# A change to a kernel

A Trainium2 kernel in raw Bass. Each change is traced through the code before it is run; then its result is given, and at the end why.

## The inputs

From the reference program:

~~~python
D_MODEL = 1024
BATCH = 1
SEQ = 256
DEPTH = 2
DEC_BATCH = 8
DEC_SEQ = 1
PAST_LEN = 1024
PAGE_SIZE = 128
N_A_LAYERS = DEPTH // 2
N_B_LAYERS = DEPTH - N_A_LAYERS
CHUNK = 128
D_SGU = 2 * D_MODEL
SGU_GROUPS = 8
SGU_GROUP_DIM = D_SGU // SGU_GROUPS
N_HEADS = 16
QK_NOPE_DIM = 128
QK_ROPE_DIM = 64
V_HEAD_DIM = 128
Q_LORA_RANK = 384
KV_LORA_RANK = 256
ROPE_THETA = 10000.0
D_FF = -(-8 * D_MODEL // (3 * 256)) * 256
ATTN_SCALE = (QK_NOPE_DIM + QK_ROPE_DIM) ** -0.5
EPS = 1e-6
Q_BLOCK = 128
kernel_name = "yoco_chunk_sgu_mla_decoder_step"
_drawn_inputs = setup_inputs
def setup_inputs(seed: int = 0) -> dict:
    key = jax.random.key(seed)
    ks = jax.random.split(key, 26)
    f32 = jnp.float32
    def w(k, shape, fan_in):
        return jax.random.normal(k, shape, f32) * fan_in ** -0.5
    def gain(k, shape):
        return 1.0 + 0.05 * jax.random.normal(k, shape, f32)
    n_pages = PAST_LEN // PAGE_SIZE
    n_used = DEC_BATCH * n_pages
    n_phys = n_used + max(1, n_used // 4)
    perm = jax.random.permutation(ks[3], n_phys)[:n_used]
    page_table = perm.reshape(DEC_BATCH, n_pages).astype(jnp.int32)
    return {
        "x_prompt": jax.random.normal(ks[0], (BATCH, SEQ, D_MODEL), f32),
        "x_sample": jax.random.normal(ks[1], (DEC_BATCH, DEC_SEQ, D_MODEL), f32),
        "cache_kv_latent": jax.random.normal(ks[2], (n_phys, PAGE_SIZE, KV_LORA_RANK), f32),
        "cache_k_rope": jax.random.normal(ks[4], (n_phys, PAGE_SIZE, QK_ROPE_DIM), f32),
        "page_table": page_table,
        "norm_mix": gain(ks[5], (DEPTH, D_MODEL)),
        "sgu_w_in": w(ks[6], (N_A_LAYERS, D_MODEL, 2 * D_SGU), D_MODEL),
        "sgu_v_norm": gain(ks[7], (N_A_LAYERS, D_SGU)),
        "sgu_w_s": 0.5 * w(ks[8], (N_A_LAYERS, SGU_GROUPS, CHUNK, CHUNK), CHUNK),
        "sgu_b_s": 1.0 + 0.1 * jax.random.normal(ks[9], (N_A_LAYERS, SGU_GROUPS, CHUNK), f32),
        "sgu_w_out": w(ks[10], (N_A_LAYERS, D_SGU, D_MODEL), D_SGU),
        "norm_ffn": gain(ks[11], (DEPTH, D_MODEL)),
        "ffn_w_in": w(ks[12], (DEPTH, D_MODEL, 2 * D_FF), D_MODEL),
        "ffn_w_out": w(ks[13], (DEPTH, D_FF, D_MODEL), D_FF),
        "kv_norm": gain(ks[14], (D_MODEL,)),
        "w_dkv": w(ks[15], (D_MODEL, KV_LORA_RANK + QK_ROPE_DIM), D_MODEL),
        "kv_latent_norm": gain(ks[16], (KV_LORA_RANK,)),
        "w_uk": w(ks[17], (KV_LORA_RANK, N_HEADS, QK_NOPE_DIM), KV_LORA_RANK),
        "w_uv": w(ks[18], (KV_LORA_RANK, N_HEADS, V_HEAD_DIM), KV_LORA_RANK),
        "w_dq": w(ks[19], (N_B_LAYERS, D_MODEL, Q_LORA_RANK), D_MODEL),
        "q_norm": gain(ks[20], (N_B_LAYERS, Q_LORA_RANK)),
        "w_uq": w(ks[21], (N_B_LAYERS, Q_LORA_RANK, N_HEADS * (QK_NOPE_DIM + QK_ROPE_DIM)), Q_LORA_RANK),
        "w_o": w(ks[22], (N_B_LAYERS, N_HEADS * V_HEAD_DIM, D_MODEL), N_HEADS * V_HEAD_DIM),
        "final_norm": gain(ks[23], (D_MODEL,)),
    }
def setup_inputs(seed=0):
    import zlib
    import numpy as np
    out = dict(_drawn_inputs(seed))
    spreads = {}
    factors = {'q_norm': 8.0}
    for name, (base, spread) in spreads.items():
        noise = np.random.default_rng([zlib.crc32(name.encode()), seed]).standard_normal(out[name].shape)
        drawn = base * np.exp(spread * noise) if base else spread * noise
        out[name] = __import__('jax').numpy.asarray(drawn.astype(out[name].dtype))
    for name, factor in factors.items():
        out[name] = (out[name] * factor).astype(out[name].dtype)
    return out
~~~

## The kernel

This version passes the check below. Parts that the changes do not touch are left out, as marked.

~~~python
from contextlib import ExitStack
import numpy as np
import concourse.bass as bass
from concourse import mybir
F32 = mybir.dt.float32
F32R = mybir.dt.float32r
I32 = mybir.dt.int32
ACT = mybir.ActivationFunctionType
ALU = mybir.AluOpType
AX = mybir.AxisListType.X
P = 128
D = 1024
NP_, NS = 256, 8
T = NP_ + NS
# ... lines 15 to 20 left out
H = 16
PAIRS = H // 2
# ... lines 23 to 44 left out
for _name, _chunks, _slabs in (("v", KS, KS), ("u", KS, KS), ("so", KD, 2 * KD), ("fi0", 0, 2 * KF),
                               ("fo0", KD, FO * KD), ("dq", KQ, KQ), ("kv", 3, 3), ("qa", 0, 3 * PAIRS * KQ // BLK), ("pr", 0, PAIRS),
# ... lines 47 to 57 left out
def wait(eng, sem, c, i=0, k=0):
    if isinstance(i, int):
        if c + k * i > 0:
            eng.wait_ge(sem, c + k * i)
    else:
        eng.wait_ge(sem, i * k + c if k else c)
def build(nc, xT, w_stream, w_uv, gains, v_gain, lat_gain, q_gain, wsT, ws00_in, bs, cosT, sinT, w_ukT, pages, table,
          y_out, c_out, kr_out, v_out):
    with ExitStack() as ctx:
        def sb(name, shape, dt=F32, c=ctx):
            return c.enter_context(nc.sbuf_tensor(name, shape, dt))
        def sem(name):
            return ctx.enter_context(nc.semaphore(name))
        ps = ctx.enter_context(nc.psum_tensor("ps", [P, 8, 512], F32))
# ... lines 72 to 93 left out
        off_diag = sb("off_diag", [NS, NS, H])
        on_diag = sb("on_diag", [NS, NS, H])
        strips = sb("strips", [P, H])
# ... lines 97 to 109 left out
            ws00 = sb("ws00", [P, GROUPS, 1], c=a)
            vs = sb("vs", [P, KS, NS], c=a)
            mbs = sb("mbs", [P, KS, NS], c=a)
            yv = sb("yv", [P, NS + 2], c=a)
            Rv = sb("Rv", [P, NS + 2], c=a)
            vthi = sb("vthi", [P, KS, 2, P], F32R, a)
            vtlo = sb("vtlo", [P, KS, 2, P], F32R, a)
            u = sb("u", [P, 4, T], c=a)
            ghi = sb("ghi", [P, KS, T], F32R, a)
            glo = sb("glo", [P, KS, T], F32R, a)
        with ExitStack() as f:
            ahi = sb("ahi", [P, KF, T], F32R, f)
            alo = sb("alo", [P, KF, T], F32R, f)
            f_end = sb("f_end", [P, 1], c=f)
        with ExitStack() as g:
            x2_gap = sb("x2_gap", [P, X2_AT], c=g)
            x2hi = sb("x2hi", [P, KD, T], F32R, g)
# ... lines 127 to 140 stand in the diff
        qns = sb("qns", [P, H, NS])
        swap = work[:, 6, 0:P]
        def parts(x):
            x = x.rearrange("p a b -> p (a b)")
            return (x[:, 0:3 * T].rearrange("p (a b) -> p a b", a=3),
                    x[:, 0:2 * NP_].rearrange("p (a b) -> p a b", a=2),
                    x[:, 3 * T:3 * T + 6 * P].rearrange("p (a b) -> p a b", a=2),
                    x[:, 3 * T + 6 * P:3 * T + 6 * P + 2 * NP_].rearrange("p (a b) -> p a b", a=2))
        cqhi, vhi, pthi, khi = parts(xhi[:])
        cqlo, vlo, ptlo, klo = parts(xlo[:])
        acc = ps[:, 5, 0:T]
        Rq = tt[:, 2, :]
        pr = tt[:].rearrange("p a t -> p (a t)")[:, 0:6 * P].rearrange("p (e k) -> p e k", e=2)
        ps_ = sq[:].rearrange("p a t -> p (a t)")[:, 0:2 * P]
        pT = sq[:].rearrange("p a t -> p (a t)")[:, 2 * P:4 * P].rearrange("p (b k) -> p b k", b=2)
        flat = work[:].rearrange("p a t -> p (a t)")
        os_ = flat[:, 0:NS * LAT].rearrange("p (s c) -> p s c", s=NS)
        qlt = flat[:, 0:4 * LAT].rearrange("p (a c) -> p a c", a=4)
        qrs = flat[:, 7 * T:7 * T + PAIRS * NS].rearrange("p (a s) -> p a s", a=PAIRS)
        last_pages = pg[:, BUFS - 1].rearrange("p g k -> p (g k)")
        ukT = last_pages[:, 0:H * LAT].rearrange("p (h c) -> p h c", h=H)
        uvraw = last_pages[:, 0:H * LAT].rearrange("p (h v) -> p h v", v=P)
# ... lines 163 to 168 left out
        dd, ww = by_strip(room(NS, 5 * H)), by_strip(room(NS, 5 * H))
        lw = room(NS, 4 * H).rearrange("p (j h) -> p j h", j=4)
        l4, ll, rr, wn, mn, nsn = (room(NS, H) for _ in range(6))
        wt = room(NS, P).rearrange("p (j h) -> p j h", j=4)
        wnd = room(NS, NS * H).rearrange("p (s h) -> p s h", s=NS)
        nst = room(NS, NS * H).rearrange("p (s h) -> p s h", s=NS)
        cNs = room(NS, LAT)
        selw = room(P, NS * H).rearrange("p (s h) -> p s h", s=NS)
        ols = room(P, KL * H * NS).rearrange("p (c h s) -> p c h s", c=KL, h=H)
        ov = room(P, 4 * P)
        olt = room(P, 2 * LAT)
        raw_ready = [sem(f"raw_ready{r}") for r in range(RING)]
        raw_first, hi_first, lo_first, xg_done = map(sem, ("raw_first", "hi_first", "lo_first", "xg_done"))
        h_in = [sem(f"h_in{q}") for q in range(KD // 2)]
        gains_in, sgu_in, rope_in, uk_in, uv_in, tab_in = map(
            sem, ("gains_in", "sgu_in", "rope_in", "uk_in", "uv_in", "tab_in"))
        pages_ready = [sem(f"pages_ready{r}") for r in range(BUFS)]
        v_saved, ckr_saved, y_saved = map(sem, ("v_saved", "ckr_saved", "y_saved"))
        const_done, wsm_done = map(sem, ("const_done", "wsm_done"))
        hi_ready, lo_ready, slab_used = map(sem, ("hi_ready", "lo_ready", "slab_used"))
        psum_read = sem("psum_read")
        sq_done, acc_done, sum_done, root_done, norm_step, rms_ready = map(
            sem, ("sq_done", "acc_done", "sum_done", "root_done", "norm_step", "rms_ready"))
        xhi_done, xlo_done = map(sem, ("xhi_done", "xlo_done"))
        gelu_done, wshi_done, wslo_done, vsr_done, vs_done, vt_done, vthi_done, vtlo_done = map(
            sem, ("gelu_done", "wshi_done", "wslo_done", "vsr_done", "vs_done", "vt_done", "vthi_done", "vtlo_done"))
        mix_done, mixr_done, mbs_done, gt_done, ghi_done, glo_done = map(
# ... lines 196 to 203 stand in the diff
        q_done, qnhi_done, qlow_done, rope_cos, rope_sin, rope_swap, qr_done, qrhi_done, qrlo_done = map(
            sem, ("q_done", "qnhi_done", "qlow_done", "rope_cos", "rope_sin", "rope_swap", "qr_done", "qrhi_done", "qrlo_done"))
        qns_done, qrs_done, qsr_done, ql_done, qla_done, qlb_done, qlt_done, qsla_done, qslb_done = map(
            sem, ("qns_done", "qrs_done", "qsr_done", "ql_done", "qla_done", "qlb_done", "qlt_done", "qsla_done",
                  "qslb_done"))
        k_done, khi_done, klo_done, vhi_done, vlo_done = map(
            sem, ("k_done", "khi_done", "klo_done", "vhi_done", "vlo_done"))
        sc_done, max_done, nm_done, exp_done, ri_done, pn_done, pt_done, pthi_done, ptlo_done = map(
            sem, ("sc_done", "max_done", "nm_done", "exp_done", "ri_done", "pn_done", "pt_done", "pthi_done", "ptlo_done"))
        pv_done, ohi_done, olo_done = map(sem, ("pv_done", "ohi_done", "olo_done"))
        ssc_done, snm_done, sexp_done, spt_done, ptc_done, spv_done, os_done = map(
            sem, ("ssc_done", "snm_done", "sexp_done", "spt_done", "ptc_done", "spv_done", "os_done"))
        new_done, nst_done, nsn_done, cns_done, wz_done, mn_done, dd_done, ww_done, sum_step, wt_done = map(
            sem, ("new_done", "nst_done", "nsn_done", "cns_done", "wz_done", "mn_done", "dd_done", "ww_done",
                  "sum_step", "wt_done"))
        wnd_done, wtt_done, selw_done, ol_done, olc_done, olt_done, ols_done, uvs_done, ov_done, ovt_done, ohis_done, olos_done = map(
            sem, ("wnd_done", "wtt_done", "selw_done", "ol_done", "olc_done", "olt_done", "ols_done", "uvs_done", "ov_done", "ovt_done",
                  "ohis_done", "olos_done"))
        y_done, hg_done = map(sem, ("y_done", "hg_done"))
# ... lines 223 to 235 left out
        def kr_ready(e):
            e.wait_ge(kr_done, 1)
        def turned_bank(p):
            return ps[:, 5 if p % 2 else 3, 0:T]
# ... lines 240 to 303 left out
        def _(pool):
# ... lines 305 to 337 left out
            for sign in (1, -1):
                pool.affine_select(out=off_diag[:], in_=off_diag[:], compare_op=ALU.is_ge, fill=NEG, base=0,
                                   pattern=[[-sign, NS], [0, H]], channel_multiplier=sign).then_inc(const_done, 1)
                pool.affine_select(out=on_diag[:], in_=on_diag[:], compare_op=ALU.is_ge, fill=0.0, base=0,
                                   pattern=[[-sign, NS], [0, H]], channel_multiplier=sign).then_inc(const_done, 1)
                pool.wait_ge(const_done, 13 if sign == 1 else 15)
            for j in range(4):
                pool.affine_select(out=strips[:], in_=strips[:], compare_op=ALU.not_equal, fill=1.0, base=-32 * j,
                                   pattern=[[-1, H]], channel_multiplier=1).then_inc(const_done, 1)
                pool.wait_ge(const_done, 16 + j)
            splits(1, AHEAD)
            for z in range(4):
                pool.tensor_copy(swap[:, 32 * z:32 * z + 32], ident[:, 32 * (z ^ 1):32 * (z ^ 1) + 32]).then_inc(swap_done, 1)
# ... lines 351 to 366 left out
        def _(act):
            def split(c, i=0, k=0):
# ... lines 369 to 372 left out
                act.activation(whi[:, c % RING, :], raw[:, c % RING, :], ACT.Copy).then_inc(hi_ready, 1)
# ... lines 374 to 388 left out
            def prepare(name, m, i=0, k=0):
# ... lines 390 to 393 left out
                else:
                    act.wait_ge(sq_done, SQ0[NQ[name]] + m + 1)
                    act.activation(h[:, at, :], h[:, at, :], ACT.Copy, scale=gn[:, G[name], at, :]).then_inc(hg_done, 1)
            def gained(name, at):
                act.activation(xhi[:, at, :], h[:, at, :], ACT.Copy,
                               scale=gn[:, G[name], at, :]).then_inc(xhi_done, 1)
                if name == "mix1":
                    act.activation(x2hi[:, at, :], h[:, at, :], ACT.Copy,
# ... lines 402 to 405 left out
            def first_high(m):
                act.wait_ge(xg_done, m + 1)
                act.activation(xhi[:, m, :], ps[:, XB[m % 3], 0:T], ACT.Copy).then_inc(xhi_done, 1)
            act.wait_ge(raw_first, 16)
            act.activation(whi[:, 0, 0:SLAB // 2], raw[:, 0, 0:SLAB // 2], ACT.Copy).then_inc(hi_first, 1)
# ... lines 411 to 413 left out
            act.activation(whi[:, 0, SLAB // 2:SLAB], raw[:, 0, SLAB // 2:SLAB], ACT.Copy).then_inc(hi_ready, 1)
# ... lines 415 to 426 left out
            def vt_hi(u_, i):
                wait(act, vt_done, u_ + 1, i, 4)
                act.activation(vthi[:, i * 4 + u_].rearrange("p a b -> p (a b)"), ps[:, 6 + u_ % 2, 0:NP_],
                               ACT.Copy).then_inc(vthi_done, 1)
            def v_chunk(u_, i):
# ... lines 432 to 437 left out
                act.activation(vsr[:, i * 4 + u_, :], v[:, u_ % 4, NP_:T], ACT.Copy).then_inc(vsr_done, 1)
# ... lines 439 to 458 left out
            def mixing_high(half):
                for c in range(2):
                    act.activation(wshi[:, c, 4 * half:4 * half + 4], wsraw[:, 4 * half:4 * half + 4], ACT.Copy,
# ... lines 462 to 470 left out
            def u_chunk(u_, i, ahead=True):
# ... lines 472 to 475 left out
                act.activation(ghi[:, i * 4 + u_, :], ps[:, 4 + u_ % 4, 0:T], ACT.Copy).then_inc(ghi_done, 1)
# ... lines 477 to 494 left out
            def ffn_in(layer):
                s0, n0 = STAGES[f"fi{layer}"]
                A0 = KF * layer
                def pair(w, i):
# ... lines 499 to 504 left out
                    act.activation(ahi[:, i * 2 + w, :], ps[:, (n0 + 2 * w + 1) % BANKS, 0:T],
                                   ACT.Copy).then_inc(ahi_done, 1)
# ... lines 507 to 521 left out
            for d in range(KQ):
                split(s0 + d + AHEAD)
                act.wait_ge(cqr_done, d + 1)
                square(NQ["q"], d, ps[:, d, 0:T])
            s0, n0 = STAGES["kv"]
            split(s0 + AHEAD)
            root("q")
            split(s0 + 1 + AHEAD)
            act.wait_ge(lat_done, 1)
            square(NQ["lat"], 0, ps[:, 6, 0:T])
            act.wait_ge(gqs_done, 1)
            for d in range(KQ):
                act.wait_ge(cqs_done, d + 1)
                act.activation(cqhi[:, d, :], ps[:, d, 0:T], ACT.Copy, scale=gq[:, d, :]).then_inc(cqhi_done, 1)
            act.wait_ge(lat_done, 2)
            square(NQ["lat"], 1, ps[:, 7, 0:T])
            split(s0 + 2 + AHEAD)
            def splits_up_to(c, done):
                for x in range(done, c):
                    split(x)
# ... lines 542 to 548 stand in the diff
                    x = 3 * p + 1 + e
                    done = splits_up_to(QA_S + KQ * x // BLK + AHEAD + 1, done)
                    wait_query(act, x)
                    act.activation(qns[:, 2 * p + e, :], ps[:, 1 + e, NP_:T], ACT.Copy).then_inc(qns_done, 1)
                    act.activation(ohi[:, 2 * p + e, :], ps[:, 1 + e, 0:T], ACT.Copy).then_inc(qnhi_done, 1)
                return done
# ... lines 555 to 564 stand in the diff
            for g in range(1, PAIRS // 2):
                turned_queries(2 * g - 2)
                turned_queries(2 * g - 1)
                done = queries(2 * g, done)
                if g == 1:
                    act.wait_ge(c_done, KL)
                    act.activation(cThi[:], ps[:, 6:8, 0:NP_], ACT.Copy).then_inc(cthi_done, 1)
                    act.activation(cT[:], ps[:, 6:8, 0:T], ACT.Copy).then_inc(ct_done, 1)
                done = queries(2 * g + 1, done)
            turned_queries(PAIRS - 2)
            turned_queries(PAIRS - 1)
            def keys_high(p):
                act.wait_ge(k_done, p + 1)
                act.wait_ge(sc_done, 2 * p)
                act.activation(khi, key_views(4), ACT.Copy).then_inc(khi_done, 1)
            def values_high(p):
                act.wait_ge(slab_used, PR_S + p + 1)
                act.wait_ge(pv_done, p)
                act.activation(vhi, key_views(1), ACT.Copy).then_inc(vhi_done, 1)
# ... lines 584 to 588 left out
            def turned_high(p, e):
                act.wait_ge(pt_done, 2 * p + e + 1)
                act.wait_ge(pv_done, p)
                act.activation(pthi[:, e, :], ps[:, 2 + e, 0:3 * P], ACT.Copy).then_inc(pthi_done, 1)
            def heads_high(p):
                act.wait_ge(pv_done, p + 1)
                act.activation(ohi[:, 2 * p:2 * p + 2, 0:NP_], key_views(0), ACT.Copy).then_inc(ohi_done, 1)
# ... lines 596 to 600 left out
            def sample_turned(s):
                act.wait_ge(spt_done, s + 1)
                act.wait_ge(spv_done, s)
                act.activation(pT, key_views(6)[:, :, 0:P], ACT.Copy).then_inc(ptc_done, 1)
            def sample_out(s):
                act.wait_ge(spv_done, s + 1)
                act.activation(os_[:, s, :], ps[:, 7, 0:LAT], ACT.Copy).then_inc(os_done, 1)
            keys_high(0)
            act.wait_ge(ql_done, 1)
            act.activation(qlt[:, 0:2, :], key_views(6), ACT.Copy).then_inc(qla_done, 1)
            for p in range(PAIRS):
                exponentials(p, 0)
                if p == 0:
                    act.wait_ge(qlt_done, 1)
                    act.activation(qsl[:, 0].rearrange("p s (g j) -> p s g j", j=4),
                                   ps[:, 6, :].rearrange("p (g j s) -> p s g j", g=4, j=4)[:, 0:NS],
                                   ACT.Copy).then_inc(qsla_done, 1)
# ... lines 618 to 620 left out
                if p == PAIRS - 1:
                    act.wait_ge(uvs_done, 1)
                    act.activation(ov, ps[:, 6, :], ACT.Copy).then_inc(ov_done, 1)
# ... lines 624 to 626 left out
                if p == JOIN + 1:
                    act.wait_ge(ol_done, 1)
                    act.activation(olt, ps[:, 7, :], ACT.Copy).then_inc(olc_done, 1)
# ... lines 630 to 633 left out
                if p < PAIRS - 1:
                    keys_high(p + 1)
                else:
                    act.wait_ge(ovt_done, 1)
                    act.activation(ohi[:, :, NP_:T], ps[:, 4, :].rearrange("p (h s) -> p h s", h=H)[:, :, 0:NS],
                                   ACT.Copy).then_inc(ohis_done, 1)
# ... lines 640 to 655 left out
        def _(dve):
            def lo_of(out, full, hi):
                return dve.tensor_tensor(out, full, hi.bitcast(F32), ALU.subtract)
            def add_square(q, m, i=0, k=0):
# ... lines 660 to 669 left out
                dve.tensor_tensor(total[:] if last else acc, acc, sq[:, m % 2, :], ALU.add).then_inc(acc_done, 1)
            def inverse_root(name, R):
                refined(NQ[name], ps[:, 4, 0:T], yr[:], R[:])
            def refined(q, square, y, R):
                dve.wait_ge(root_done, q + 1)
                n = NORMS[q][1]
                dve.scalar_tensor_tensor(out=square, in0=square, scalar=n * EPS, in1=y, op0=ALU.add,
# ... lines 677 to 681 left out
                dve.scalar_tensor_tensor(out=R, in0=square, scalar=1.5, in1=y, op0=ALU.add,
# ... lines 683 to 700 left out
            def first_low(m):
                dve.wait_ge(xhi_done, m + 1)
                lo_of(xlo[:, m, :], ps[:, XB[m % 3], 0:T], xhi[:, m, :]).then_inc(xlo_done, 1)
# ... lines 704 to 716 left out
            def vt_lo(u_, i):
                at = i * 4 + u_
                wait(dve, vthi_done, u_ + 1, i, 4)
                lo_of(vtlo[:, at].rearrange("p a b -> p (a b)"), ps[:, 6 + u_ % 2, 0:NP_],
# ... lines 721 to 744 left out
            def mixing_low(half):
                g = slice(4 * half, 4 * half + 4)
# ... lines 747 to 763 left out
            dve.tensor_tensor(by_group(mbs[:]), by_group(mbs[:]), bsb[:, :, 0:1].broadcast_to([P, GROUPS, 2 * NS]),
                              ALU.add).then_inc(mbs_done, 1)
            dve.wait_ge(mbs_done, 2)
            scaled_u(2, 0)
            def gate(u_, i):
# ... lines 769 to 771 left out
                dve.tensor_copy(ps[:, bank, NP_:T], mbs[:, at, :]).then_inc(mbc_done, 1)
                mixed = ps[:, bank, 0:NP_].rearrange("p (a t) -> p a t", a=2)
                dve.scalar_tensor_tensor(out=mixed, in0=mixed, scalar=gv[:, at, :],
                                         in1=bsb[:, i * 2 + u_ // 2, :].unsqueeze(1).broadcast_to([P, 2, P]),
                                         op0=ALU.mult, op1=ALU.add).then_inc(mixr_done, 1)
# ... lines 777 to 780 left out
            def u_chunk(u_, i, ahead=True):
# ... lines 782 to 786 left out
                lo_of(glo[:, at, :], ps[:, 4 + u_ % 4, 0:T], ghi[:, at, :]).then_inc(glo_done, 1)
# ... lines 788 to 796 left out
            def residual(stage, name, per):
                s0, n0 = STAGES[stage]
                def chunk(m, i, k):
                    at = i * k + m if k else m
                    wait(dve, slab_used, s0 + per * (m + 1), i, per * k)
                    dve.tensor_tensor(h[:, at, :], ps[:, (n0 + m) % BANKS, 0:T], h[:, at, :],
                                      ALU.add).then_inc(psum_read, 1)
# ... lines 804 to 806 left out
            def ffn_in(layer):
                s0, n0 = STAGES[f"fi{layer}"]
                A0 = KF * layer
                def pair(w, i):
# ... lines 811 to 815 left out
                    dve.tensor_tensor(up, up, Ra[:], ALU.mult).then_inc(usc_done, 1)
                    wait(dve, usc_done, A0 + w + 1, i, 2)
                    wait(dve, silu_done, A0 + w + 1, i, 2)
                    dve.tensor_tensor(up, up, sq[:, w % 2, :], ALU.mult).then_inc(act_done, 1)
                    wait(dve, ahi_done, A0 + w + 1, i, 2)
                    lo_of(alo[:, i * 2 + w, :], up, ahi[:, i * 2 + w, :]).then_inc(alo_done, 1)
                inverse_root(f"ffn{layer}", Ra)
                if layer == 0:
                    dve.wait_ge(v_saved, 16)
                else:
                    dve.wait_ge(ckr_saved, 32)
                for w in range(2):
                    pair(w, 0)
                with dve.Fori(1, KF // 2) as i:
                    for w in range(2):
                        pair(w, i)
            residual("so", "ffn0", 2)
# ... lines 833 to 842 stand in the diff
            for d in range(KQ):
                dve.wait_ge(slab_used, s0 + d + 1)
                dve.tensor_tensor(ps[:, d, 0:T], ps[:, d, 0:T], Ra[:], ALU.mult).then_inc(cqr_done, 1)
                add_square(NQ["q"], d)
            s0, n0 = STAGES["kv"]
            def latent(e):
                dve.wait_ge(slab_used, s0 + e + 1)
                c = ps[:, 6 + e, 0:T]
                dve.tensor_tensor(c, c, Ra, ALU.mult).then_inc(lat_done, 1)
            latent(0)
            inverse_root("q", Rq)
            def normed(d):
                dve.tensor_tensor(ps[:, d, 0:T], ps[:, d, 0:T], Rq, ALU.mult).then_inc(cqs_done, 1)
            def normed_low(d):
                dve.wait_ge(cqs_done, d + 1)
                dve.wait_ge(cqhi_done, d + 1)
                dve.scalar_tensor_tensor(out=cqlo[:, d, :], in0=ps[:, d, 0:T], scalar=gq[:, d, :],
                                         in1=cqhi[:, d, :].bitcast(F32), op0=ALU.mult,
                                         op1=ALU.subtract).then_inc(cqlo_done, 1)
# ... lines 862 to 865 left out
            normed(2)
            normed_low(1)
            normed_low(2)
            latent(1)
            for e in range(KL):
                add_square(NQ["lat"], e)
            kp = ps[:, 3, 0:T]
            dve.wait_ge(slab_used, s0 + 3)
            dve.tensor_tensor(kp, kp, Ra, ALU.mult).then_inc(krs_done, 1)
            dve.wait_ge(krs_done, 1)
            dve.wait_ge(cqlo_done, KQ)
            dve.tensor_tensor(Ra, kp, sinb, ALU.mult).then_inc(krsin_done, 1)
            dve.tensor_tensor(tt[:, 0, :], kp, cosb, ALU.mult).then_inc(psum_read, KQ + 3)
            def keys_turned():
                dve.wait_ge(krswap_done, 1)
                dve.wait_ge(psum_read, QA_N)
                dve.tensor_tensor(ps[:, 5, 0:T], ps[:, 5, 0:T], tt[:, 0, :], ALU.add).then_inc(krsum_done, 1)
# ... lines 883 to 892 stand in the diff
                    chunk = ps[:, 6 + c, 0:T]
                    dve.scalar_tensor_tensor(out=chunk, in0=chunk, scalar=gl[:, c, :], in1=Rc, op0=ALU.mult,
                                             op1=ALU.mult).then_inc(c_done, 1)
            def latents_low():
                dve.wait_ge(cthi_done, 1)
                dve.wait_ge(ct_done, 1)
                dve.wait_ge(c_done, KL)
                lo_of(cTlo[:], ps[:, 6:8, 0:NP_], cThi[:]).then_inc(ctlo_done, 1)
            def query_rope(p):
                wait_query(dve, 3 * p)
                if p > 1:
                    dve.wait_ge(rope_swap, p - 1)
                    dve.wait_ge(qr_done, p - 1)
                dve.tensor_tensor(tt[:, 1 + p % 2, :], ps[:, 0, 0:T], sinb, ALU.mult).then_inc(rope_sin, 1)
                dve.tensor_tensor(sq[:, p % 2, :], ps[:, 0, 0:T], cosb, ALU.mult).then_inc(rope_cos, 1)
            def query_low(p, e):
                dve.wait_ge(qnhi_done, 2 * p + e + 1)
                lo_of(olo[:, 2 * p + e, :], ps[:, 1 + e, 0:T], ohi[:, 2 * p + e, :]).then_inc(qlow_done, 1)
            def query_turned(p):
                dve.wait_ge(rope_cos, p + 1)
# ... lines 913 to 920 stand in the diff
            keys_turned()
            inverse_root("lat", Rc)
            keys_turned_low()
            query_rope(1)
            query_low(1, 0)
            query_low(1, 1)
            for g in range(1, PAIRS // 2):
                query_turned(2 * g - 2)
                query_turned(2 * g - 1)
                query_rope(2 * g)
                query_turned_low(2 * g - 2)
                query_turned_low(2 * g - 1)
                if g == 1:
                    latents()
                query_low(2 * g, 0)
                query_low(2 * g, 1)
                query_rope(2 * g + 1)
                query_low(2 * g + 1, 0)
                if g == 1:
                    latents_low()
                if g == 2:
                    dve.memset(qsr[ROPE:P, 0], 0.0).then_inc(qsr_done, 1)
                    dve.memset(qsr[0:ROPE, 1], 0.0).then_inc(qsr_done, 1)
                query_low(2 * g + 1, 1)
            for p in (PAIRS - 2, PAIRS - 1):
                query_turned(p)
            for p in (PAIRS - 2, PAIRS - 1):
                query_turned_low(p)
            def keys_low(p):
                dve.wait_ge(khi_done, p + 1)
# ... lines 951 to 962 stand in the diff
                                    qrs[64 * e:64 * e + 64]).then_inc(qsr_done, 1)
            def values_low(p):
                dve.wait_ge(vhi_done, p + 1)
                dve.wait_ge(pv_done, p)
                lo_of(vlo, key_views(1), vhi).then_inc(vlo_done, 1)
            def maximum(p, e):
                dve.wait_ge(sc_done, 2 * p + e + 1)
                if p:
                    dve.wait_ge(pt_done, 2 * p + e - 1)
                for part, (lo, hi_) in enumerate(((0, P), (P, 3 * P))):
                    dve.tensor_tensor_reduce(out=pr[:, e, lo:hi_], in0=ps[:, 2 + e, lo:hi_], in1=mask[:, lo:hi_], scale=1.0,
                                             scalar=NEG, op0=ALU.add, op1=ALU.max,
                                             accum_out=mxh[:, e, part:part + 1]).then_inc(max_done, 1)
                dve.wait_ge(max_done, 2 * (2 * p + e) + 2)
                dve.tensor_scalar(nmh[:, e, :], mxh[:, e, :], -1.0, None, ALU.mult).then_inc(nm_done, 1)
            def normal(p, e):
                dve.wait_ge(exp_done, 2 * (2 * p + e) + 2)
# ... lines 980 to 984 left out
            def turned_low(p, e):
                dve.wait_ge(pthi_done, 2 * p + e + 1)
                dve.wait_ge(pv_done, p)
                lo_of(ptlo[:, e, :], ps[:, 2 + e, 0:3 * P], pthi[:, e, :]).then_inc(ptlo_done, 1)
            def heads_low(p):
                dve.wait_ge(ohi_done, p + 1)
                lo_of(olo[:, 2 * p:2 * p + 2, 0:NP_], key_views(0), ohi[:, 2 * p:2 * p + 2, 0:NP_]).then_inc(olo_done, 1)
# ... lines 992 to 994 left out
            maxima, sums = (ps[0:NS, 5, x * P:(x + 1) * P].rearrange("p (j h) -> p j h", j=4)[:, :, 0:H] for x in (1, 2))
            def differences():
# ... lines 997 to 1000 left out
                dve.tensor_tensor(nst, ps[0:NS, 5, 0:P].rearrange("p (s h) -> p s h", s=NS), off_diag[:],
                                  ALU.add).then_inc(nst_done, 1)
# ... lines 1003 to 1009 left out
                dve.tensor_tensor(dd[:, 0:4, :], mn.unsqueeze(1).broadcast_to([NS, 4, H]), maxima,
                                  ALU.subtract).then_inc(dd_done, 1)
                dve.tensor_tensor(dd[:, 4, :], mn, nsn, ALU.subtract).then_inc(dd_done, 1)
            def weights():
# ... lines 1014 to 1016 left out
                dve.tensor_reduce(l4, lw.rearrange("p j h -> p h j"), AX, ALU.add).then_inc(sum_step, 1)
                dve.wait_ge(sum_step, 2)
                dve.tensor_tensor(ll, l4, ww[:, 4, :], ALU.add).then_inc(sum_step, 1)
# ... lines 1020 to 1023 left out
                dve.tensor_tensor(wt[:, :, 0:H], ww[:, 0:4, :], rr.unsqueeze(1).broadcast_to([NS, 4, H]),
# ... lines 1025 to 1027 left out
                dve.tensor_tensor(wnd, on_diag[:], wn.unsqueeze(1).broadcast_to([NS, NS, H]), ALU.mult).then_inc(wnd_done, 1)
            def spread():
                dve.wait_ge(wtt_done, 1)
                dve.tensor_tensor(selw, strips[:].unsqueeze(1).broadcast_to([P, NS, H]),
                                  ps[:, 5, 3 * P:3 * P + NS].unsqueeze(2).broadcast_to([P, NS, H]),
                                  ALU.mult).then_inc(selw_done, 1)
            for p in range(PAIRS):
# ... lines 1035 to 1051 left out
                if p < PAIRS - 1:
                    keys_low(p + 1)
                else:
                    dve.wait_ge(ohis_done, 1)
                    lo_of(olo[:, :, NP_:T], ps[:, 4, :].rearrange("p (h s) -> p h s", h=H)[:, :, 0:NS],
                          ohi[:, :, NP_:T]).then_inc(olos_done, 1)
                if p == JOIN:
                    differences()
                if p == JOIN + 1:
                    dve.wait_ge(olt_done, 1)
                    dve.tensor_copy(ols, ps[:, 5, :].rearrange("p (c s k) -> p c k s", c=KL, s=NS)[:, :, 0:H]).then_inc(
# ... lines 1063 to 1075 left out
        def _(pe):
            def passes(out, whi_, wlo_, mhi, mlo, start, stop):
                pe.matmul(out, whi_, mhi, start=start, stop=False)
                pe.matmul(out, whi_, mlo, start=False, stop=False)
                return pe.matmul(out, wlo_, mhi, start=False, stop=stop)
            def main(c, n, blocks, rhs, i=0, ks=0, kn=0, ready=None, part=None, bank_free=True, bank=None):
# ... lines 1082 to 1084 left out
                for b in range(*part or (blocks,)):
# ... lines 1086 to 1090 left out
                    w = slice(j * P, j * P + P)
                    last = passes(out, whi[:, s % RING, w], wlo[:, s % RING, w], *rhs(b), b == 0, b == blocks - 1)
# ... lines 1093 to 1110 left out
            for b in range(KD // 2):
                pe.wait_ge(xlo_done, b + 1)
                w = slice(b * P, b * P + P)
# ... lines 1114 to 1119 left out
            for b in range(KD // 2, KD):
                pe.wait_ge(xlo_done, b + 1)
                w = slice(b * P, b * P + P)
                last = passes(ps[:, 0, 0:T], whi[:, 0, w], wlo[:, 0, w], *x_of(b), False, b == KD - 1)
# ... lines 1124 to 1135 left out
            def mix(u_, i):
# ... lines 1137 to 1139 left out
                for c in range(2):
                    last = passes(ps[:, 4 + u_ % 4, c * P:c * P + P], vthi[:, at, c, :], vtlo[:, at, c, :],
# ... lines 1142 to 1149 left out
            pe.matmul(ps[:, 4, 0:NS], ones[:], total[:, NP_:T], start=True, stop=True)
# ... lines 1151 to 1214 left out
            def query_chunk(p, z):
                x = 3 * p + z
                if p == 0:
                    pe.wait_ge(cqlo_done, z + 1)
# ... lines 1219 to 1221 left out
                    pe.wait_ge(qlow_done, 2 * p - 2 + z)
                for b in range(KQ):
                    at = KQ * x + b
                    s, j = QA_S + at // BLK, at % BLK
                    if j == 0:
                        pe.wait_ge(lo_ready, s + 1)
                    if x == 0:
                        pe.wait_ge(cqlo_done, b + 1)
                    w = slice(j * P, j * P + P)
                    last = passes(ps[:, z, 0:T], whi[:, s % RING, w], wlo[:, s % RING, w],
                                  cqhi[:, b, :], cqlo[:, b, :], b == 0, b == KQ - 1)
                    if j == BLK - 1:
                        last.then_inc(slab_used, 1)
                    elif b == KQ - 1:
                        last.then_inc(q_done, 1)
            def query_swap(p):
                pe.wait_ge(rope_sin, p + 1)
# ... lines 1239 to 1248 stand in the diff
                    query_chunk(p, z)
            queries(0)
            pe.wait_ge(cqs_done, KQ)
            norm_sum("lat")
            pe.wait_ge(krsin_done, 1)
            pe.wait_ge(swap_done, 4)
            pe.matmul(ps[:, 5, 0:T], swap, Ra, start=True, stop=True).then_inc(krswap_done, 1)
            queries(1)
            for p in range(2, PAIRS, 2):
                query_swap(p - 2)
                query_swap(p - 1)
                queries(p)
                queries(p + 1)
            query_swap(PAIRS - 2)
            query_swap(PAIRS - 1)
            def keys(p, e):
                s = (PR_S + p) % RING
# ... lines 1266 to 1268 left out
                for c in range(KL):
                    w = slice((KL * e + c) * P, (KL * e + c + 1) * P)
                    last = passes(ps[:, 4, e * NP_:(e + 1) * NP_], whi[:, s, w], wlo[:, s, w], cThi[:, c, :],
# ... lines 1272 to 1274 left out
            def values(p):
                s = (PR_S + p) % RING
                if p:
                    pe.wait_ge(vlo_done, p)
                if p == JOIN + 1:
                    pe.wait_ge(cns_done, 1)
                for kb in range(2):
                    for c in range(KL):
                        w = slice((4 + 2 * c) * P, (6 + 2 * c) * P)
                        k = slice(kb * P, kb * P + P)
                        last = passes(ps[:, 1, kb * NP_:(kb + 1) * NP_], cThi[:, c, k], cTlo[:, c, k], whi[:, s, w],
                                      wlo[:, s, w], c == 0, c == KL - 1)
                last.then_inc(slab_used, 1)
            def scores(p):
                pe.wait_ge(klo_done, p + 1)
                if p:
                    pe.wait_ge(ptlo_done, 2 * p)
                for e in range(2):
                    for lo, width, q0 in ((0, P, 0), (P, 2 * P, P)):
                        out = ps[:, 2 + e, lo:lo + width]
# ... lines 1295 to 1302 stand in the diff
                for b in range(3):
                    last = pe.transpose(ps[:, 2 + e, b * P:b * P + P], pr[:, e, b * P:b * P + P], ident[:])
                last.then_inc(pt_done, 1)
            def attend(p):
                if p:
                    pe.wait_ge(olo_done, p)
                pe.wait_ge(vlo_done, p + 1)
                for e in range(2):
                    pe.wait_ge(ptlo_done, 2 * p + e + 1)
                    w = slice(e * P, e * P + P)
                    passes(ps[:, 0, e * NP_:(e + 1) * NP_], vhi[:, 0, w], vlo[:, 0, w], pthi[:, e, 0:NP_],
                           ptlo[:, e, 0:NP_], True, False)
                    last = passes(ps[:, 0, e * NP_ + P:(e + 1) * NP_], vhi[:, 1, w], vlo[:, 1, w],
                                  pthi[:, e, NP_:3 * P], ptlo[:, e, NP_:3 * P], False, True)
                last.then_inc(pv_done, 1)
            def sample_queries():
                pe.wait_ge(zero_done, 1)
                pe.wait_ge(ct_done, 1)
                pe.wait_ge(ctlo_done, 1)
                pe.wait_ge(qns_done, H)
# ... lines 1323 to 1336 left out
            def sample_scores(s):
# ... lines 1338 to 1345 left out
                def strip(j):
                    return ps[32 * j:32 * j + H, 5, 0:2 * P].rearrange("p (g k) -> p g k", g=2)
# ... lines 1348 to 1363 left out
            def sample_attend(s):
# ... lines 1365 to 1367 left out
                for b in range(2):
                    for j in range(4):
                        last = pe.matmul(ps[32 * j:32 * j + H, 7, 0:LAT], pT[:, b, 32 * j:32 * j + H],
                                         pg[:, s % BUFS, 2 * j + b, KEYT:PAGE], start=b == 0, stop=b == 1)
                last.then_inc(spv_done, 1)
            def totals():
                pe.wait_ge(sexp_done, NS)
                pe.wait_ge(vlo_done, JOIN + 1)
                for c in range(KL):
                    pe.matmul(ps[0:NS, 5, 0:P], cT[:, c, NP_:T], qsl[:, c].rearrange("p s h -> p (s h)"), start=c == 0,
                              stop=False)
                pe.matmul(ps[0:NS, 5, 0:P], kr[:, NP_:T], qsr[:, 0].rearrange("p s h -> p (s h)"), start=False, stop=True)
                pe.transpose(ps[0:NS, 5, P:2 * P], nms[:], ident[:])
                pe.transpose(ps[0:NS, 5, 2 * P:3 * P], rss[:], ident[:])
                for c in range(KL):
                    last = pe.transpose(ps[0:NS, 1, c * P:(c + 1) * P], cT[:, c, NP_:T], ident[:])
# ... lines 1384 to 1388 left out
            def sample_latents():
# ... lines 1390 to 1393 left out
                for a in range(2):
                    for j in range(4):
                        pe.matmul(ps[32 * j:32 * j + H, 7, a * LAT:(a + 1) * LAT], wnd[:, 4 * a + j, :], cNs, start=True,
                                  stop=False)
                    for j in range(4):
                        last = pe.matmul(ps[32 * j:32 * j + H, 7, a * LAT:(a + 1) * LAT], selw[:, 4 * a + j, :],
# ... lines 1400 to 1410 left out
                pe.wait_ge(uv_in, 16)
                pe.wait_ge(ols_done, 1)
                for g in range(4):
                    for c in range(KL):
                        for j in range(4):
                            hd = 4 * g + j
                            last = pe.matmul(ps[32 * j:32 * j + NS, 6, g * P:(g + 1) * P], ols[:, c, hd, :],
                                             uvraw[:, KL * hd + c, :], start=c == 0, stop=c == KL - 1)
                last.then_inc(uvs_done, 1)
            def turn_sample_heads():
                pe.wait_ge(klo_done, PAIRS)
                pe.wait_ge(ov_done, 1)
                for g in range(4):
                    last = pe.transpose(ps[:, 4, g * P:(g + 1) * P], ov[:, g * P:(g + 1) * P], ident[:])
                last.then_inc(ovt_done, 1)
            pe.wait_ge(ctlo_done, 1)
            for e in range(2):
# ... lines 1428 to 1434 stand in the diff
                if p == 0:
                    turn_sample_queries()
                if p and END[p - 1] is not None:
                    turn_probs(END[p - 1])
                if p == JOIN + 1:
                    turn_weights()
                if p == PAIRS - 1:
                    sample_heads()
                values(p)
                if p and END[p - 1] is not None:
                    sample_attend(END[p - 1])
                if MID[p] is not None:
                    sample_scores(MID[p])
                if p == JOIN + 1:
                    sample_latents()
                for e in range(2):
                    turn(p, e)
                    if p < PAIRS - 1:
                        keys(p + 1, e)
                if p == PAIRS - 1:
# ... lines 1455 to 1482 left out
def kernel(**inputs):
# ... lines 1484 to 1496 left out
    w_uq = x["w_uq"][0].reshape(KQ, P, H, NOPE + ROPE)
    blocks = []
    for p in range(PAIRS):
# ... lines 1500 to 1503 left out
    uk, uv = (x[w].reshape(KL, P, H, P).transpose(2, 0, 1, 3) for w in ("w_uk", "w_uv"))
    for p in range(PAIRS):
# ... lines 1506 to 1515 left out
    pos = np.concatenate([np.arange(NP_, dtype=f32), np.full(NS, PAST, f32)])
# ... lines 1517 to 1519 left out
    arrays = {
        "xT": np.concatenate([x["x_prompt"].reshape(NP_, D), x["x_sample"].reshape(NS, D)]).T,
        "w_stream": w_stream,
        "w_uv": x["w_uv"].reshape(KL, P, H, P).transpose(1, 2, 0, 3).reshape(P, H * KL, P),
# ... lines 1524 to 1550 left out
    return (y[:NP_][None], y[NP_:][:, None], c[:NP_][None], krot[:NP_][None], c[NP_:][:, None], krot[NP_:][:, None],
            v[None, :, None])
~~~

## The check

Each version is built for the chip and then run in the instruction-level simulator with its race detector on. The run must end, and the outputs must be finite and agree with the reference within bounds. A version can fail by a data race, a semaphore race, a deadlock, NaN or inf, wrong values, a read of memory that it has not written, or a refusal by the build. The simulator fills memory that was never written with NaN and refuses most reads of bytes that still belong to an earlier tile. The race detector takes semaphore waits and drains, with what follows from them, as order. Queue order serves between TensorE's matmuls and transposes, except in the row-tile case below; on another engine it does not order a compute instruction's write after an earlier compute instruction's read, whatever the distance. It also counts as data races, when nothing orders them, two engines on one PSUM bank and 32-partition quadrant, reads included; two matmuls from different row tiles of one tiling mode into one bank and quadrant; and two Pool instructions in which different Q7 cores both read or both write the same 16 partitions, the cores being counted from each operand's start partition. A wait on an engine's compute instruction covers its earlier compute instructions. Most reads of SBUF or PSUM bytes last written under another tensor's name are refused, padding included.

## Change 1, to the kernel above

~~~diff
--- before.py
+++ after.py
@@ -127,14 +127,13 @@
             x2lo = sb("x2lo", [P, KD, T], F32R, g)
         ohi = sb("ohi", [P, H, T], F32R)
         olo = sb("olo", [P, H, T], F32R)
-        qrhi = sb("qrhi", [P, PAIRS, T], F32R)
-        qrlo = sb("qrlo", [P, PAIRS, T], F32R)
+        qrb = sb("qrb", [P, H, NP_], F32R)
         cT = sb("cT", [P, KL, T])
         kr = sb("kr", [P, T])
         cThi = sb("cThi", [P, KL, NP_], F32R)
         cTlo = sb("cTlo", [P, KL, NP_], F32R)
-        krzhi = sb("krzhi", [P, 2, NP_], F32R)
-        krzlo = sb("krzlo", [P, 2, NP_], F32R)
+        krhi = sb("krhi", [P, NP_], F32R)
+        krlo = sb("krlo", [P, NP_], F32R)
         pg = sb("pg", [P, BUFS, PAGES, PAGE])
         qsl = sb("qsl", [P, KL, NS, H])
         qsr = sb("qsr", [P, 2, NS, H])
@@ -196,8 +195,8 @@
             sem, ("mix_done", "mixr_done", "mbs_done", "gt_done", "ghi_done", "glo_done"))
         mbc_done, gsc_done, usc_done = map(sem, ("mbc_done", "gsc_done", "usc_done"))
         silu_done, act_done, ahi_done, alo_done = map(sem, ("silu_done", "act_done", "ahi_done", "alo_done"))
-        swap_done, cqr_done, lat_done, cqs_done, cqhi_done, cqlo_done, krs_done, krsin_done, krswap_done, krsum_done, kr_done, krz_done, krhi_done, krlo_done = map(
-            sem, ("swap_done", "cqr_done", "lat_done", "cqs_done", "cqhi_done", "cqlo_done", "krs_done", "krsin_done", "krswap_done", "krsum_done", "kr_done", "krz_done", "krhi_done",
+        swap_done, cqr_done, lat_done, cqs_done, cqhi_done, cqlo_done, krs_done, krsin_done, krswap_done, krsum_done, kr_done, krhi_done, krlo_done = map(
+            sem, ("swap_done", "cqr_done", "lat_done", "cqs_done", "cqhi_done", "cqlo_done", "krs_done", "krsin_done", "krswap_done", "krsum_done", "kr_done", "krhi_done",
                   "krlo_done"))
         gqs_done, c_done, ct_done, cthi_done, ctlo_done, zero_done = map(
             sem, ("gqs_done", "c_done", "ct_done", "cthi_done", "ctlo_done", "zero_done"))
@@ -542,7 +541,10 @@
                 return max(c, done)
             def turned_queries(p):
                 act.wait_ge(qr_done, p + 1)
-                act.activation(qrhi[:, p, :], turned_bank(p), ACT.Copy).then_inc(qrhi_done, 1)
+                act.activation(qrs[:, p, :], turned_bank(p)[:, NP_:T], ACT.Copy).then_inc(qrs_done, 1)
+                for e in range(2):
+                    r = slice(64 * e, 64 * e + 64)
+                    act.activation(qrb[r, 2 * p + e, :], turned_bank(p)[r, 0:NP_], ACT.Copy).then_inc(qrhi_done, 1)
             def queries(p, done):
                 done = splits_up_to(QA_S + KQ * 3 * p // BLK + AHEAD + 1, done)
                 for e in range(2):
@@ -555,10 +557,7 @@
             done = queries(0, QA_S + AHEAD)
             root("lat")
             act.wait_ge(krsum_done, 1)
-            act.wait_ge(krz_done, 4)
-            for e in range(2):
-                act.activation(krzhi[64 * e:64 * e + 64, e, :], ps[64 * e:64 * e + 64, 5, 0:NP_],
-                               ACT.Copy).then_inc(krhi_done, 1)
+            act.activation(krhi[:], ps[:, 5, 0:NP_], ACT.Copy).then_inc(krhi_done, 1)
             act.activation(kr[:], ps[:, 5, 0:T], ACT.Copy).then_inc(kr_done, 1)
             done = queries(1, done)
             table(ACT.Exp)
@@ -833,10 +832,6 @@
             ffn_in(0)
             residual("fo0", "mix1", FO)
             s0, n0 = STAGES["dq"]
-            for e in range(2):
-                other = slice(64 * (1 - e), 64 * (1 - e) + 64)
-                dve.memset(krzhi[other, e, :].bitcast(F32), 0.0).then_inc(krz_done, 1)
-                dve.memset(krzlo[other, e, :].bitcast(F32), 0.0).then_inc(krz_done, 1)
             dve.wait_ge(rope_in, 64)
             dve.tensor_scalar(gq[:], gq[:], SCALE, None, ALU.mult).then_inc(gqs_done, 1)
             inverse_root("mix1", Ra)
@@ -883,10 +878,8 @@
             def keys_turned_low():
                 dve.wait_ge(krsum_done, 1)
                 kr_ready(dve)
-                for e in range(2):
-                    dve.wait_ge(krhi_done, e + 1)
-                    lo_of(krzlo[64 * e:64 * e + 64, e, :], ps[64 * e:64 * e + 64, 5, 0:NP_],
-                          krzhi[64 * e:64 * e + 64, e, :]).then_inc(krlo_done, 1)
+                dve.wait_ge(krhi_done, 1)
+                lo_of(krlo[:], ps[:, 5, 0:NP_], krhi[:]).then_inc(krlo_done, 1)
             def latents():
                 dve.wait_ge(rms_ready, NQ["lat"] + 1)
                 for c in range(KL):
@@ -913,8 +906,10 @@
                 dve.wait_ge(rope_swap, p + 1)
                 dve.tensor_tensor(turned_bank(p), turned_bank(p), sq[:, p % 2, :], ALU.add).then_inc(qr_done, 1)
             def query_turned_low(p):
-                dve.wait_ge(qrhi_done, p + 1)
-                lo_of(qrlo[:, p, :], turned_bank(p), qrhi[:, p, :]).then_inc(qrlo_done, 1)
+                for e in range(2):
+                    dve.wait_ge(qrhi_done, 2 * p + e + 1)
+                    r, other = slice(64 * e, 64 * e + 64), slice(64 - 64 * e, 128 - 64 * e)
+                    lo_of(qrb[other, 2 * p + e, :], turned_bank(p)[r, 0:NP_], qrb[r, 2 * p + e, :]).then_inc(qrlo_done, 1)
             query_rope(0)
             query_low(0, 0)
             query_low(0, 1)
@@ -951,12 +946,9 @@
                 dve.wait_ge(sc_done, 2 * p)
                 lo_of(klo, key_views(4), khi).then_inc(klo_done, 1)
             keys_low(0)
-            dve.wait_ge(qrlo_done, PAIRS)
-            dve.tensor_tensor(qrs, qrhi[:, :, NP_:T].bitcast(F32), qrlo[:, :, NP_:T].bitcast(F32),
-                              ALU.add).then_inc(qrs_done, 1)
             dve.wait_ge(ql_done, 2)
             dve.tensor_copy(qlt[:, 2:4, :], key_views(7)).then_inc(qlb_done, 1)
-            dve.wait_ge(qrs_done, 1)
+            dve.wait_ge(qrs_done, PAIRS)
             for z in range(2):
                 for e in range(2):
                     dve.tensor_copy(qsr[64 * z:64 * z + 64, z].rearrange("p s (a e) -> p a s e", e=2)[:, :, :, e],
@@ -1239,10 +1231,10 @@
                 if p == 0:
                     pe.wait_ge(psum_read, QA_N)
                 elif p == 1:
-                    pe.wait_ge(krlo_done, 2)
+                    pe.wait_ge(krlo_done, 1)
                     kr_ready(pe)
                 else:
-                    pe.wait_ge(qrlo_done, p - 1)
+                    pe.wait_ge(qrlo_done, 2 * p - 2)
                 pe.matmul(turned_bank(p), swap, tt[:, 1 + p % 2, :], start=True, stop=True).then_inc(rope_swap, 1)
             def queries(p):
                 for z in range(3):
@@ -1295,8 +1287,8 @@
                         qs = slice(q0, q0 + P)
                         passes(out, ohi[:, 2 * p + e, qs], olo[:, 2 * p + e, qs], khi[:, e, 0:width], klo[:, e, 0:width],
                                True, False)
-                        last = passes(out, qrhi[:, p, qs], qrlo[:, p, qs], krzhi[:, e, 0:width], krzlo[:, e, 0:width],
-                                      False, True)
+                        pe.matmul(out, qrb[:, 2 * p + e, qs], krhi[:, 0:width], start=False, stop=False)
+                        last = pe.matmul(out, qrb[:, 2 * p + e, qs], krlo[:, 0:width], start=False, stop=True)
                     last.then_inc(sc_done, 1)
             def turn(p, e):
                 pe.wait_ge(pn_done, 2 * (2 * p + e) + 2)
@@ -1428,7 +1420,7 @@
                 keys(0, e)
             sample_queries()
             pe.wait_ge(qlow_done, 2 * PAIRS)
-            pe.wait_ge(qrlo_done, PAIRS)
+            pe.wait_ge(qrlo_done, H)
             pe.wait_ge(krlo_done, 2)
             for p in range(PAIRS):
                 scores(p)
~~~

### Trace

1. The hunks, in order.
 - Buffers: `qrhi`/`qrlo` `[P, PAIRS, T]` become one `qrb` `[P, H, NP_]`. `krzhi`/`krzlo` `[P, 2, NP_]` become `krhi`/`krlo` `[P, NP_]`.
 - Semaphores: `krz_done` is dropped.
 - ScalarE `turned_queries`: writes `qrs[:, p, :]` from columns NP_:T, then two half-partition writes into `qrb`; `qrhi_done` rises by 2 per pair and `qrs_done` by 1.
 - ScalarE keys: one full `krhi` write instead of two halves; the wait on `krz_done` goes.
 - VectorE: four memsets go.
 - VectorE `keys_turned_low`: one `krlo` write and one `krlo_done` increment.
 - VectorE `query_turned_low`: two writes per pair into the opposite half of `qrb`; `qrlo_done` rises by 2 per pair.
 - VectorE after `keys_low(0)`: the `qrs` sum goes; the wait becomes `qrs_done` at PAIRS.
 - PE `query_swap`: `krlo_done` threshold 2 becomes 1; `qrlo_done` threshold p - 1 becomes 2p - 2.
 - PE `scores`: the three rope passes become two matmuls with `qrb`.
 - PE before the pair loop: the `qrlo_done` threshold becomes H; `pe.wait_ge(krlo_done, 2)` stands as context.

2. Space. `qrb` takes 16·256·4 = 16384 bytes against 2·8·264·4 = 16896. The key buffers take 2048 bytes against 4096. The total shrinks by 2560 bytes per partition, so no space refusal arises here. Later tensors such as `pg` move down by up to 2560 bytes relative to the scoped region holding `x2hi`. `X2_AT` and the page loads are left out, so this overlap cannot be settled from the printed lines.

3. Does the packed query compute the same product? For e = 0, rows 0-63 of `qrb[:, 2p]` hold the high part, and `other = slice(64, 128)` receives the low part. For e = 1, r = 64-127 and other = 0-63. With `krhi` holding the key in both halves, as the old code's use of bank 5 rows 64e to 64e+64 for each head implies, the first matmul gives qhi·khi + qlo·khi. The second, with `krlo`, gives qhi·klo + qlo·klo. The old three terms are present plus a small fourth. The values agree.

4. Who writes `qrb` before PE reads it? ScalarE writes rows r and VectorE rows other, for both e and all 8 pairs, so all 16 heads and 128 partitions are covered. Reads begin after `pe.wait_ge(qrlo_done, H)`: 8 pairs times 2 is 16 = H. Each VectorE low write follows its `qrhi_done` wait, so the last low write also implies the high writes. This count closes.

5. Does VectorE collide with ScalarE in the turned bank? For pair 0, VectorE waits `qrhi_done >= 1` and reads rows 0-63, while ScalarE may still read rows 64-127 for e = 1. These are different quadrants, which the Trainium skill's PSUM page states run clean on one bank. The `qrs` read of all 128 rows comes earlier on ScalarE and is covered by the wait on its later instruction. For e = 1 the wait is 2, after ScalarE's read of those rows.

6. Does PE overwrite a turned bank too soon? `query_swap(2)` waits `qrlo_done >= 2`, both lows of pair 0, the previous user of bank 3. `query_swap(7)` waits 12, both lows of pair 5. Since each low follows the ScalarE reads, including the `qrs` read, the bank is free. For p = 1 the wait is `krlo_done >= 1`, and one increment arrives; bank 5 is then free of key reads, `kr_ready(pe)` covering ScalarE's.

7. Operand legality. The low write has one PSUM input and one SBUF input in rows r and writes rows other. A 64-row shift between input and output already occurs in the `qsr` copies from `qrs`. No instruction has two SBUF tensor inputs in different quadrants, so the VectorE page's hang clause for such inputs does not apply. The matmul operands are F32R on both sides. Nothing here calls for a refusal.

8. `qrs` lies in `work` at 7·264 = 1848, width 64; `qlt` ends at 1024 and `swap` occupies 1584 to 1711, so neither overlaps it. `os_` ends at 2048 and overlaps, but is written by `sample_out`, later. Any earlier users of that row of `work` are in omitted lines. The VectorE wait `qrs_done >= PAIRS` is met by eight increments from `turned_queries`.

9. The removed `krz_done`: its printed wait, increments and declaration leave together. `krhi_done` now rises once, and `keys_turned_low` waits 1, which is met.

10. The remaining `krlo_done` wait. Increments: `lo_of(krlo[:], ps[:, 5, 0:NP_], krhi[:]).then_inc(krlo_done, 1)`, with no loop around it. `keys_turned_low()` is called once, between `inverse_root("lat", Rc)` and `query_rope(1)`. The final value is therefore 1. Could another line raise it? The old code had exactly two, from the loop over e, matching both of its thresholds of 2; no other printed line increments it. The context line `pe.wait_ge(krlo_done, 2)` before `for p in range(PAIRS): scores(p)` keeps the old count.

11. Consequence. PE stops at that wait, before `scores(0)`. `sc_done` never rises, so VectorE halts in `maximum(0, 0)` at `sc_done >= 1`, ScalarE is starved in the exponentials, and the outputs that follow are never produced. No engine downstream can supply the second increment. The stall does not depend on schedule.

12. Weighing. The stuck wait is certain on every schedule by the printed lines. Possible races from the shifted layout or from earlier use of `work` rest on unseen lines. Numerics, bank ordering and the other semaphore counts close. The forecast is a hang on TensorE at `krlo_done >= 2`, with the value stuck at 1.

Verdict before the run: it deadlocks (chance of passing: 3 in 100).

### Result

The version deadlocked.

~~~text
DeadlockException: Deadlock detected!
simulate(): machine quiescent with 27 timeline(s) still parked — deadlock:
  core 0 I-1583: parked on SemWait { wait: SyncWait { sync_type: semaphore, id: 126, ant_name: Some("hi_ready"), wait_mode: sem_ge_reg, wait_value: None, wait_reg: Some("Pool_tmp_1580") }, receive_overhead_ns: 35 }
  core 0 I-2442: parked on SemWait { wait: SyncWait { sync_type: semaphore, id: 203, ant_name: Some("nm_done"), wait_mode: sem_ge_imm, wait_value: Some(1), wait_reg: None }, receive_overhead_ns: 8 }
  core 0 I-3889: parked on SemWait { wait: SyncWait { sync_type: semaphore, id: 201, ant_name: Some("sc_done"), wait_mode: sem_ge_imm, wait_value: Some(1), wait_reg: None }, receive_overhead_ns: 7 }
[cut]
~~~

## Trying a fix

Steps 10 and 11 found this. VectorE's I-3889 wants `sc_done` 1 and I-2442 wants `nm_done` 1, both downstream of `scores(0)`; TensorE's own line is likely in the cut part. The stale `krlo_done` 2 must become 1; no other printed wait on it remains stale.

~~~diff
--- before.py
+++ after.py
@@ -1422,5 +1422,5 @@
             pe.wait_ge(qlow_done, 2 * PAIRS)
             pe.wait_ge(qrlo_done, H)
-            pe.wait_ge(krlo_done, 2)
+            pe.wait_ge(krlo_done, 1)
             for p in range(PAIRS):
                 scores(p)
~~~

The one increment now meets the wait, and it follows the whole `krlo` write, which itself follows the `krhi` write, so `scores(0)` has both key operands. No count or space total changes. What remains is the moved `pg` against `x2hi`, the earlier write of `qrs` into `work`, and the packed matmuls' values. The first two rest on left-out lines, so the risk is moderate. Chance of passing: 82 in 100.

The patched version passed the check.

The run confirms that the stall is gone and that the check finds no second fault behind it; the patched version was not run on a chip. The patch cures the fault. It gives up no part of the change and adds no order: `query_swap(1)` has already made TensorE wait for `krlo_done` at 1. The printed part of the message does not show TensorE's parked wait; the pass after a change to that one wait alone shows that it was the cause.

## Why change 1 failed

The rule is the code's own arithmetic: a `wait_ge` above the sum of all increments is never met, on any schedule. Before the change the loop over `e` in `keys_turned_low` supplied two increments, one for each half, and that protected both waits. A chip would hang too: the Trainium skill's page on debugging hangs lists an unsatisfiable set of semaphore waits as a usual cause (not run on a chip).

The trace in hindsight. The forecast was right, by the real cause. Step 10 decided it, and step 11's `sc_done` chain matches the message.

The patched version, differing in one wait, settles the doubts left in steps 2 and 8, which rested on left-out lines about the shifted layout and earlier users of `work`, as far as the simulator goes.

To carry over. When a change alters how many increments a semaphore receives, recount the total and check every wait on that name, including those outside the diff's changed lines.
